# A change to a kernel

A Trainium2 kernel in raw Bass. Each change is traced through the code before it is run; then its result is given, and at the end why.

## The inputs

From the reference program:

~~~python
D_MODEL = 1024
BATCH = 1
SEQ = 256
DEPTH = 1
GRID_W = 64
CTX_LEN = 256
N_MIXERS = 2
N_A_LAYERS = (DEPTH + N_MIXERS - 1) // N_MIXERS
N_B_LAYERS = DEPTH // N_MIXERS
EPS = 1e-6
HG_EXPAND = 128
HG_HEADS = D_MODEL // HG_EXPAND
HG_DK = HG_EXPAND
HG_DV = D_MODEL // HG_HEADS
HG_F = HG_HEADS * HG_DK
CHUNK = 64
D_RNN = D_MODEL
LRU_BLOCKS = 4
LRU_BW = D_RNN // LRU_BLOCKS
LRU_CONV_W = 4
LRU_C = 8.0
D_FF = 2816
FFN_CONV_W = 3
RET_HEADS = 4
RET_DK = 128
RET_DV = 256
RET_CHUNK = 128
SWA_HEADS = 8
SWA_KV_HEADS = 2
SWA_DH = 64
WINDOW = 128
D_FF_2 = 4 * D_MODEL
RET_QK = RET_HEADS * RET_DK
RET_V = RET_HEADS * RET_DV
SWA_Q = SWA_HEADS * SWA_DH
SWA_KV = SWA_KV_HEADS * SWA_DH
IN_SPLITS = (RET_QK, RET_QK, RET_V, RET_V, SWA_Q, SWA_KV, SWA_KV, D_MODEL, D_MODEL)
D_IN = sum(IN_SPLITS)
SPLIT_IDX = tuple(int(i) for i in np.cumsum(IN_SPLITS)[:-1])
_drawn_inputs = setup_inputs
def setup_inputs(seed=0):
    out = dict(first_inputs(seed))
    for name, value in second_inputs(seed + 1).items():
        if name != "x":
            out[name + "_2"] = value
    return out
def setup_inputs(seed=0):
    import zlib
    import numpy as np
    out = dict(_drawn_inputs(seed))
    spreads = {}
    factors = {'hg_lb_logits': 8.0,
     'hg_gnorm': 2.758,
     'ffn_conv_b': 2.94,
     'sinks_2': 3.299,
     'post_mix_norm_2': 3.718,
     'pre_mlp_norm_2': 12.264,
     'post_mlp_norm_2': 15.99}
    for name, (base, spread) in spreads.items():
        noise = np.random.default_rng([zlib.crc32(name.encode()), seed]).standard_normal(out[name].shape)
        drawn = base * np.exp(spread * noise) if base else spread * noise
        out[name] = __import__('jax').numpy.asarray(drawn.astype(out[name].dtype))
    for name, factor in factors.items():
        out[name] = (out[name] * factor).astype(out[name].dtype)
    return out
~~~

## The kernel

This version passes the check below. Parts that the changes do not touch are left out, as marked.

~~~python
from contextlib import ExitStack
import numpy as np
import concourse.bass as bass
from concourse import mybir
F32 = mybir.dt.float32
F32R = mybir.dt.float32r
I32 = mybir.dt.int32
ACT = mybir.ActivationFunctionType
ALU = mybir.AluOpType
AX = mybir.AxisListType.X
P = 128
D = 1024
KT = D // P
T = 256
TC = 2 * T
# ... lines 16 to 18 left out
ADA = 6 * KT
# ... lines 20 to 23 left out
HEADS = 8
# ... lines 25 to 38 left out
N_HEAD = KT
N_HOUT = N_HEAD + 4 * HEADS
N_FFN = N_HOUT + KT
N_IN2 = N_FFN + 3 * JF
# ... lines 43 to 58 left out
CON = {"ident": 0, "ones": P, "scan": 2 * P, "decay": 2 * P + 2 * TC, "dist": 2 * P + 2 * TC + 3 * P * R_HEADS}
# ... lines 60 to 62 left out
def constants():
# ... lines 64 to 66 left out
    scan = np.ones(TC, np.float32)
# ... lines 68 to 95 left out
HOUT_BANKS = (0, 1, 2, 4)
# ... lines 97 to 115 left out
def ffn_first(j):
    return N_FFN + (2 * j if j < 2 else 3 * j - 2)
def mlp_first(j):
    return N_MLP + (j if j < 2 else 2 * j - 2)
class Chunk:
    def __init__(self, base, m=0, i=0, per=0):
        assert per % RING == 0
        self.n = i * per + (base + m)
        self.slot = (base + m) % RING
        self.round = i * (per // RING) + (base + m) // RING
        self.least = base + m
def build(nc, tok_in, cc_in, ada_in, stream_in, par_in, con_in, msk_in, sink_in, post_mix_in, post_mlp_in, out):
    ctx = ExitStack()
    with ctx:
# ... lines 130 to 132 left out
        def S(name):
            if name not in sems:
                sems[name] = ctx.enter_context(nc.semaphore(name))
            return sems[name]
# ... lines 137 to 144 left out
        xres = sb("xres", KT * T)
        tok = sb("tok", KT * TC)
        wide = sb("wide", KT * TC)
        h_hi = sb("h_hi", KT * TC, F32R)
        h_lo = sb("h_lo", KT * TC, F32R)
        y_hi = sb("y_hi", KT * T, F32R)
        y_lo = sb("y_lo", KT * T, F32R)
        small = sb("small", 480)
        arena = sb("arena", ARENA)
        psum = [ctx.enter_context(nc.psum_tensor(f"bank{i}", [P, 512], F32)) for i in range(8)]
        ident = con[:, 0:P]
        ones = con[:, P:2 * P]
# ... lines 157 to 176 left out
        mod = tiny(ADA)
# ... lines 178 to 211 left out
        sc_both = wide[:, 3584:3584 + NB * P]
# ... lines 213 to 216 left out
        ones_r = y_hi[:, (KT - 2) * T:(KT - 2) * T + P]
        o_sq_hi, o_sq_lo = (y[:, (KT - 1) * T:KT * T] for y in (y_hi, y_lo))
# ... lines 219 to 221 left out
        late_sum = [xres[:, 0:D], part(D)]
        late_raw = [xres[:, D:2 * D], part(D)]
# ... lines 224 to 227 left out
        mod_rows = [xres[:, q * 512:(q + 1) * 512] for q in range(QUARTERS)]
# ... lines 229 to 242 left out
        post_mlp = xres[:, 0:D]
# ... lines 244 to 256 left out
        r_t = wide[:, 0:8 * T]
        r_sq = part(2 * T)
        r_rs = wide[:, 8 * T:(8 + R_HEADS) * T]
# ... lines 260 to 270 left out
        d1 = wide[:, 0:2 * T]
        qg_s = wide[:, 3072:3584]
        e_qe = wide[:, 512:1024]
        e_ke = wide[:, 1024:1536]
        e_qd = wide[:, 1536:2048]
        e_kd = wide[:, 2048:3072]
# ... lines 277 to 301 left out
        def hi(act, c):
            if c.least >= N_ALL:
                return
            act.wait_ge(S(f"loaded{c.slot}"), c.round * 16 + 16)
            if c.least >= RING:
                act.wait_ge(S("multiplied"), c.n - (RING - 1))
            act.activation(w_hi[c.slot][:, :], raw[c.slot][:, :], ACT.Copy).then_inc(S("split_hi"), 1)
        def lo(dve, c):
# ... lines 310 to 312 left out
            dve.tensor_tensor(w_lo[c.slot][:, :], raw[c.slot][:, :], w_hi[c.slot][:, :].bitcast(F32),
                              ALU.subtract).then_inc(S("split_lo"), 1)
        def three(pe, dst, w, cols, a_hi, a_lo, start, stop):
            hi_w, lo_w = w_hi[w][:, cols], w_lo[w][:, cols]
            pe.matmul(dst, hi_w, a_hi, start=start, stop=False, skip_group_check=True)
            pe.matmul(dst, hi_w, a_lo, start=False, stop=False, skip_group_check=True)
            return pe.matmul(dst, lo_w, a_hi, start=False, stop=stop, skip_group_check=True)
        def column_tile(pe, c, dst, width, n_tok, between=None, behind=KT // 2 - 1):
            pe.wait_ge(S("split_lo"), c.n + 1)
            for k in range(KT):
                last = three(pe, dst, c.slot, slice(k * P, k * P + P), h_hi[:, k * width:k * width + n_tok],
                             h_lo[:, k * width:k * width + n_tok], k == 0, k == KT - 1)
                if between is not None and k == behind:
                    between()
            last.then_inc(S("multiplied"), 1)
        def first_columns_late(pe, chunks, dsts, input_tiles):
            for c in chunks:
                pe.wait_ge(S("split_lo"), c.n + 1)
            for k in range(KT):
                pe.wait_ge(S("h_hi"), input_tiles + k + 1)
                for c, dst in zip(chunks, dsts):
                    for w in (w_hi, w_lo):
                        pe.matmul(dst, w[c.slot][:, k * P:k * P + P], h_hi[:, k * T:k * T + T], start=k == 0 and w is w_hi,
                                  stop=False, skip_group_check=True)
            for k in range(KT):
                pe.wait_ge(S("h_lo"), input_tiles + k + 1)
                for c, dst in zip(chunks, dsts):
                    last = pe.matmul(dst, w_hi[c.slot][:, k * P:k * P + P], h_lo[:, k * T:k * T + T], start=False,
                                     stop=k == KT - 1, skip_group_check=True)
                    if k == KT - 1:
                        last.then_inc(S("multiplied"), 1)
        def row_tile(pe, c, banks, a_hi, a_lo, first, stop, halfway=None):
            pe.wait_ge(S("split_lo"), c.n + 1)
            for m in range(KT):
                last = three(pe, psum[banks[m // 2]][:, (m % 2) * T:(m % 2) * T + T], c.slot,
                             slice(m * P, m * P + P), a_hi, a_lo, first and m % 2 == 0, stop)
                if stop and m in (1, 3, 5):
                    last.then_inc(S("bank_done"), 1)
# ... lines 351 to 356 stand in the diff
            for n in range(4):
                x, w = slice((n // 2) * P, (n // 2) * P + P), slice((n % 2) * 512, (n % 2) * 512 + 512)
                for c, (a_hi, a_lo) in zip(chunks, acts):
                    start, end = first and c is chunks[0], stop and c is chunks[-1]
                    hi_w, lo_w = w_hi[c.slot][:, w], w_lo[c.slot][:, w]
                    pe.matmul(psum[banks[n]][:, :], a_hi[:, x], hi_w, start=start, stop=False, skip_group_check=True)
                    pe.matmul(psum[banks[n]][:, :], a_hi[:, x], lo_w, start=False, stop=False, skip_group_check=True)
                    last = pe.matmul(psum[banks[n]][:, :], a_lo[:, x], hi_w, start=False, stop=end, skip_group_check=True)
                    if n == 3:
                        last.then_inc(S("multiplied"), 1)
                if stop and n < 3:
                    last.then_inc(S("bank_done"), 1)
        def wait_bank(engine, product, n_done, b):
            if b < 3:
                engine.wait_ge(S("bank_done"), 3 * product + b + 1)
            else:
                engine.wait_ge(S("multiplied"), n_done)
        def log_exp_tables(act):
            act.preload_act_table_set("natural_log_exp_and_others")
        def by_tile(x, n=KT):
            return x.rearrange("p (k t) -> p k t", k=n)
# ... lines 378 to 395 stand in the diff
        def norm_rstd(act, k, summed, bank=7, dst=rstd[:, 0:T], eps=eps):
            act.wait_ge(S("norm_summed"), summed)
            act.activation(dst, psum[bank][:, 0:T], ACT.Ln, scale=1.0 / D, bias=eps).then_inc(S("norm_rstd"), 1)
            act.wait_ge(S("norm_rstd"), 2 * k + 1)
            act.activation(dst, dst, ACT.Exp, scale=-0.5).then_inc(S("norm_rstd"), 1)
        def wait_residual(engine, update, m):
            engine.wait_ge(S("residual"), update * KT + m + 1)
        def square_residual(act, update, first=0, end=KT):
            for m in range(first, end):
                wait_residual(act, update, m)
                act.activation(wide[:, m * T:m * T + T], xres[:, m * T:m * T + T], ACT.Square).then_inc(S("norm_squares"), 1)
        normed = wide[:, KT * T:2 * KT * T]
        final_rstd = rstd[:, T:2 * T]
        weighted = normed[:, (KT - 1) * T:KT * T]
        def add_weighted_squares(dve, m):
            square = wide[:, m * T:m * T + T]
            dve.wait_ge(S("norm_squares"), KT + m + 1)
            if m == 0:
                dve.wait_ge(S("final_weights"), 2)
                dve.tensor_scalar(weighted, square, final_sq[:, 0:1], None, ALU.mult).then_inc(S("weighted"), 1)
            else:
                dve.wait_ge(S("weighted"), m)
                dve.scalar_tensor_tensor(weighted, square, final_sq[:, m:m + 1], weighted, ALU.mult,
                                         ALU.add).then_inc(S("weighted"), 1)
        def weighted_sum(pe):
            pe.wait_ge(S("weighted"), KT)
            pe.matmul(psum[0][:, 0:T], ones, weighted, start=True, stop=True).then_inc(S("norm_summed"), 1)
# ... lines 423 to 432 stand in the diff
            if m == 0:
                dve.wait_ge(S("norm_rstd"), 2 * 3)
            dve.scalar_tensor_tensor(x, x, p1("final", m), final_rstd, ALU.mult, ALU.mult).then_inc(S("residual"), 1)
        def split_h_hi(act, q, shift):
            for m in range(KT):
                act.wait_ge(S("h_full"), (q - 1) * KT + m + 1)
                x, dst = normed[:, m * T:m * T + T], h_hi[:, m * T:m * T + T]
                act.activation(dst, x, ACT.Identity, bias=shift(m)).then_inc(S("h_hi"), 1)
        def scaled_hi(act, update, m):
            x = slice(m * T, m * T + T)
            wait_residual(act, update, m)
            act.activation(h_hi[:, x], xres[:, x], ACT.Copy, scale=final_pre[:, m:m + 1]).then_inc(S("h_hi"), 1)
        def scaled_lo(dve, q, m):
            x = slice(m * T, m * T + T)
            dve.wait_ge(S("h_hi"), (q + 1) * KT + m + 1)
            dve.scalar_tensor_tensor(h_lo[:, x], xres[:, x], final_pre[:, m:m + 1], h_hi[:, x].bitcast(F32), ALU.mult,
                                     ALU.subtract).then_inc(S("h_lo"), 1)
        def norm_input(dve, q, gain, shift):
            for m in range(KT):
                dve.scalar_tensor_tensor(normed[:, m * T:m * T + T], xres[:, m * T:m * T + T], gain(m), rstd[:, 0:T],
                                         ALU.mult, ALU.mult).then_inc(S("h_full"), 1)
            for m in range(KT):
                x, dst = normed[:, m * T:m * T + T], h_lo[:, m * T:m * T + T]
                high = h_hi[:, m * T:m * T + T].bitcast(F32)
                dve.wait_ge(S("h_hi"), (q + 1) * KT + m + 1)
                dve.scalar_tensor_tensor(dst, x, shift(m), high, ALU.add, ALU.subtract).then_inc(S("h_lo"), 1)
        def add_product(dve, gain, product, n_done, banks, behind=None):
            for m in range(KT):
                if m % 2 == 0:
                    wait_bank(dve, product, n_done, m // 2)
                x = xres[:, m * T:m * T + T]
                dve.scalar_tensor_tensor(x, psum[banks[m // 2]][:, (m % 2) * T:(m % 2) * T + T], gain(m), x,
# ... lines 465 to 470 stand in the diff
            return 8 * i
        def steps_before(i):
            return 7 * i
        def square_tokens(act, i, product, n_done, banks, weight):
            for n in range(4):
                wait_bank(act, product, n_done, n)
                act.activation(by_half(wide, n), psum[banks[n]][:, :], ACT.Square,
                               accum_out=post_sum[i][:, n:n + 1]).then_inc(S("post_squares"), 1)
                if n % 2 == 1:
                    tile = n // 2
                    r = post_r[i][:, tile:tile + 1]
                    act.wait_ge(S("post_squares"), post_before(i) + n + 1)
                    act.wait_ge(S("post_step"), steps_before(i) + tile + 1)
                    act.activation(r, post_sum[i][:, n:n + 1], ACT.Ln, scale=weight(tile),
                                   bias=post_base[i][:, tile:tile + 1]).then_inc(S("post_rstd"), 1)
                    act.wait_ge(S("post_rstd"), 4 * i + 2 * tile + 1)
                    act.activation(r, r, ACT.Exp, scale=-0.5).then_inc(S("post_rstd"), 1)
        def add_post(dve, i, row, banks, base, factor):
            def scale(n):
                dve.wait_ge(S("post_squares"), post_before(i) + n + 1)
                dve.scalar_tensor_tensor(by_half(normed, n), psum[banks[n]][:, :], factor(n // 2), by_half(row, n % 2), ALU.mult,
                                         ALU.mult).then_inc(S("post_scaled"), 1)
            def add(n, parts=1):
                dve.wait_ge(S("post_scaled"), 4 * i + n + 1)
                for m in range(parts):
                    x = slice(n * 512 + m * (512 // parts), n * 512 + (m + 1) * (512 // parts))
                    dve.scalar_tensor_tensor(x_tok[:, x], normed[:, x], post_r[i][:, n // 2:n // 2 + 1],
                                             x_tok[:, x], ALU.mult, ALU.add).then_inc(S("x_new"), 1)
            def start_sum(tile):
                dve.wait_ge(S("post_squares"), post_before(i) + 2 * tile + 1)
                base(post_base[i][:, tile:tile + 1], tile).then_inc(S("post_step"), 1)
            start_sum(0)
# ... lines 503 to 515 left out
        def _(sp):
            def load(src, row, slot):
                sp.dma_start(raw[slot][:, :], src[bass.ds(row, P), :]).then_inc(S(f"loaded{slot}"), 16)
            def load_stream(i, first=0):
                for u in range(first, RING):
                    sp.wait_ge(S("split_lo"), i * RING + (u + 1 - RING))
                    load(stream_in, i * (RING * P) + u * P, u)
            sp.dma_start(cc[:, :], cc_in).then_inc(S("cc_in"), 16)
            def load_tokens(n):
                x = slice(PIECES[n] * TC, PIECES[n + 1] * TC)
# ... lines 526 to 531 left out
            def load_one(n):
                if n >= RING:
                    sp.wait_ge(S("split_lo"), n - RING + 1)
# ... lines 535 to 576 left out
            i_ffn = N_FFN // RING
# ... lines 578 to 598 left out
        def _(act):
# ... lines 600 to 607 left out
            def modulate_half(k, half):
                at, gain, shift = (k * TC, gain_l, mod) if half == 0 else (k * TC + T, gain_c, mod_c)
# ... lines 610 to 616 left out
            def square_piece(n):
                x = slice(PIECES[n] * TC, PIECES[n + 1] * TC)
                act.wait_ge(S(f"tok_in{n}"), 16)
                act.activation(wide[:, x], tok[:, x], ACT.Square).then_inc(S("tok_squares"), 1)
            def log_sum(half):
                x = slice(half * T, (half + 1) * T)
# ... lines 623 to 666 left out
            def silu_parts(h, n_done):
                act.wait_ge(S("multiplied"), n_done)
# ... lines 669 to 698 left out
            def out_hi(h):
                act.wait_ge(S("y_full"), h + 1)
                act.activation(y_hi[:, bass.ds(h * T, T)], y_f, ACT.Copy).then_inc(S("y_hi"), 1)
# ... lines 702 to 704 left out
            def head(h, at, prev, prev2):
# ... lines 706 to 719 left out
                for d in range(2):
                    act.wait_ge(S("multiplied"), at(d).n + 1)
# ... lines 722 to 739 left out
            silu_parts(HEADS - 1, N_HOUT)
            hi(act, Chunk(N_HOUT, 2))
            exps(HEADS - 1, True)
            out_squares(HEADS - 2, 1)
            hi(act, Chunk(N_HOUT, 3))
            act.wait_ge(S("late_columns"), 1)
            act.activation(late_rows, psum[6][:, :], ACT.Copy).then_inc(S("mod_rows"), 1)
            hi(act, Chunk(N_HOUT, 4))
            out_rstd(HEADS - 2, last_sum)
            hi(act, Chunk(N_HOUT, 5))
            copy_turned(2 * HEADS - 1, psum[3][:, 0:2 * P], k_dT[:, 0:2 * P])
            act.dma_start(by_tile(xres[:, :]), by_tile(tok_in)[:, :, 0:T]).then_inc(S("xres_in"), 16)
            out_hi(HEADS - 2)
            copy_turned(2 * HEADS, psum[3][:, :], k_dT[:, 2 * P:])
            hi(act, Chunk(N_HOUT, 6))
            hi(act, Chunk(N_HOUT, 7))
            out_squares(HEADS - 1, 1)
            out_rstd(HEADS - 1, last_sum)
            hi(act, Chunk(N_FFN))
            out_hi(HEADS - 1)
            hi(act, Chunk(N_FFN, 1))
            square_residual(act, 0)
            hi(act, Chunk(N_FFN, AHEAD))
            norm_rstd(act, 0, 1)
            split_h_hi(act, 1, lambda m: mod[:, 3 * KT + m:3 * KT + m + 1])
            def ffn_tile(t, p, s, n_done, has_old, between=None):
                act.wait_ge(S("multiplied"), n_done)
# ... lines 767 to 772 left out
                if between is not None:
# ... lines 774 to 777 left out
                act.activation(y_hi[:, s * T:s * T + T], u_f[p], ACT.Copy).then_inc(S("u_hi"), 1)
# ... lines 779 to 809 left out
            norm_rstd(act, 1, 2, bank=0, eps=eps_sq)
# ... lines 811 to 818 left out
            norm_rstd(act, 2, 3, bank=V_BANK, dst=final_rstd)
# ... lines 820 to 855 left out
            def ret_hi(r):
                act.wait_ge(S("r_full"), r + 1)
                x = slice(2 * r * T, 2 * (r + 1) * T)
                act.activation(y_hi[:, x], r_t[:, x], ACT.Copy).then_inc(S("r_hi"), 1)
            act.wait_ge(S("small_in"), 32)
            for t in range(TILES_IN2 + 1):
                hi(act, Chunk(N_COL, t + AHEAD))
                e = swa_at(t, 2)
                if e is not None:
# ... lines 865 to 872 left out
                if e is not None:
# ... lines 874 to 885 left out
                if r is not None:
# ... lines 887 to 907 left out
            def square_x():
                for n in range(4):
                    act.activation(by_half(wide, n), by_half(x_tok, n), ACT.Square,
                                   accum_out=x_sum[:, n:n + 1]).then_inc(S("post_squares"), 1)
            def mlp_tile(t, p, s, n_done, has_old):
                act.wait_ge(S("multiplied"), n_done)
# ... lines 914 to 917 left out
                act.activation(y_hi[:, s * T:s * T + T], u_f[p], ACT.Copy).then_inc(S("m_hi"), 1)
# ... lines 919 to 939 left out
        def _(pe):
# ... lines 941 to 963 left out
            def token_sum(m):
                pe.wait_ge(S("tok_added"), m + 1)
                pe.matmul(psum[1][:, :], ones, wide[:, 2 * m * TC:(2 * m + 1) * TC], start=m == 0, stop=m == 3,
# ... lines 967 to 972 left out
            def value_tiles(j, b, tiles):
                c, half = Chunk(j), j // 4
                k = 2 * (j % 4) + b
                hi_w, lo_w = (w[c.slot][:, b * 512:b * 512 + 512] for w in (w_hi, w_lo))
                def part(tile):
                    return psum[4 * half + tile][:, :], slice(k * TC + tile * P, k * TC + (tile + 1) * P)
# ... lines 979 to 983 left out
                pe.wait_ge(S("split_lo"), c.n + 1)
# ... lines 985 to 994 left out
            def values(j, between={}):
# ... lines 996 to 1000 left out
                last.then_inc(S("multiplied"), 1)
# ... lines 1002 to 1014 left out
            value_tiles(0, 1, [3]).then_inc(S("multiplied"), 1)
# ... lines 1016 to 1019 left out
            def add_rows(total, dst):
                for j in range(4):
                    last = pe.matmul(dst[COL * j:COL * j + COL, :], ones[:, 0:COL], total[:, j * T:j * T + T], start=True, stop=True,
# ... lines 1023 to 1032 left out
            def out_sum(h, dst):
                pe.wait_ge(S("o_squares"), 3 * (HEADS - 2) + h - (HEADS - 2) + 1)
                pe.matmul(dst, ones, o_sq, start=True, stop=True, skip_group_check=True).then_inc(S("o_summed"), 1)
            def turn_latent(bank):
                for d in range(2):
                    at = d * TC + block_at(d, 0) * P
                    last = pe.transpose(psum[bank][:, d * P:(d + 1) * P], k_d[:, at:at + P], ident)
                last.then_inc(S("k_turned"), 1)
            def turn_context(bank):
                for d in range(2):
                    for b in range(NB):
                        at = d * TC + T + b * P
                        last = pe.transpose(psum[bank][:, (2 * d + b) * P:(2 * d + b + 1) * P], k_d[:, at:at + P], ident)
                last.then_inc(S("k_turned"), 1)
            def chunk_scores(p):
                for d in range(2):
                    for b in range(NB):
                        x = d * T + b * P
                        for half in range(2):
                            for c in range(2):
                                keys = c * CH + half * HALF
                                late = half != d
                                seen = slice(x + c * CH + (half * HALF if late else 0), x + c * CH + (half * HALF + HALF if late else CH))
# ... lines 1056 to 1079 left out
            def outputs(h, p):
                pe.wait_ge(S("masked"), h * 2 + 2)
                pe.wait_ge(S("state"), h * 4 + 4)
                for b in range(NB):
                    dst = o_bank[:, b * P:(b + 1) * P]
                    pe.matmul(dst, v_cur[:, b * P:b * P + P], sc_both[:, b * P:b * P + P], start=True, stop=False,
                              skip_group_check=True)
                    for d in range(2):
                        s = block_at(d, b)
                        last = pe.matmul(dst, state[:, (2 * d + s) * P:(2 * d + s + 1) * P], q_slots(p, d)[:, b, ::2, :],
                                         start=False, stop=d == 1, skip_group_check=True)
                last.then_inc(S("o"), 1)
# ... lines 1092 to 1094 left out
            def head(h, u, at, prev, prev2):
# ... lines 1096 to 1100 left out
                column_tile(pe, at(0), psum[0][:, :], TC, TC)
                if not prev:
                    pe.wait_ge(S("v_even"), 4)
                    pe.wait_ge(S("v_odd"), 4)
                    early_columns(0)
                if prev2:
                    outputs(h - 2, u)
                def last_sum():
                    pe.wait_ge(S("qg"), h)
                    out_sum_split(h - 2, psum[2][:, T:2 * T])
                column_tile(pe, at(1), psum[1][:, :], TC, TC, last_sum if prev2 else None, KT - 3)
                if prev:
                    pe.wait_ge(S("k_far"), h * 2)
                    turn_latent(3)
                    turn_context(4)
                    if not prev2:
                        pe.wait_ge(S("v_odd"), 5)
                    chunk_scores(1 - u)
                    if prev2:
                        pe.wait_ge(S("o_n"), h - 1)
                    pe.wait_ge(S("qg"), h)
                column_tile(pe, at(2), psum[2][:, 0:T], TC, T)
                if prev:
                    key_values(h - 1)
                column_tile(pe, at(3), psum[2][:, T:2 * T], TC, T)
                if not prev:
                    pe.wait_ge(S("mod_rows"), QUARTERS + 1)
                    rows_to_columns(first_rows, psum[7]).then_inc(S("mod_columns"), 1)
            for h in range(2):
                head(h, h, lambda m: Chunk(N_HEAD, 4 * h + m), h >= 1, False)
            with pe.Fori(0, (HEADS - 2) // 2) as i:
                for u in range(2):
                    head(i * 2 + (2 + u), u, lambda m: Chunk(N_HEAD + 8, 4 * u + m, i, 8), True, True)
# ... lines 1134 to 1140 stand in the diff
            outputs(HEADS - 2, 0)
            pe.wait_ge(S("f_sigmoid"), 2 * HEADS)
            pe.wait_ge(S("qg"), HEADS)
            out_row(0)
            pe.wait_ge(S("late_summed"), LATE * HEADS)
            for g in range(LATE):
                last = add_rows(late_sum[g], psum[6][:, g * T:g * T + T])
            last.then_inc(S("late_columns"), 1)
            out_row(1)
            out_sum(HEADS - 2, psum[3][:, 0:T])
            out_row(2)
            pe.wait_ge(S("mod_rows"), QUARTERS + 2)
            rows_to_columns(late_rows, psum[6]).then_inc(S("late_columns"), 1)
            pe.wait_ge(S("k_far"), 2 * HEADS)
            pe.wait_ge(S("o_rstd"), 2 * (HEADS - 2) + 1)
            turn_latent(3)
            chunk_scores(1)
# ... lines 1158 to 1168 stand in the diff
                if first:
                    first_columns_late(pe, c, [psum[4][:, 0:T], psum[6][:, 0:T]], 2 * KT)
                    return
                if has_old:
                    pe.wait_ge(S("conv"), j * 2 - 2)
                column_tile(pe, c[0], psum[4 + p][:, 0:T], T, T)
                column_tile(pe, c[1], psum[6 + p][:, 0:T], T, T)
            def ffn_down(t, s, c, first, last):
                pe.wait_ge(S("u_lo"), t + 1)
                row_tile(pe, c, LOW_BANKS, y_hi[:, s * T:s * T + T], y_lo[:, s * T:s * T + T], first, last)
            for j in range(FFN_PEEL):
                c = ffn_first(j)
                ffn_up(j, j % 2, [Chunk(c), Chunk(c, 1)], j >= 2, j == 0)
                if j >= 2:
                    ffn_down(j - 2, (j - 2) % 4, Chunk(c, 2), j == 2, False)
            with pe.Fori(0, (JF - FFN_PEEL) // 4) as i:
                for u in range(4):
                    j = FFN_PEEL + u
                    c = [Chunk(ffn_first(FFN_PEEL), 3 * u + m, i, 12) for m in range(3)]
                    ffn_up(i * 4 + j, j % 2, c, True)
                    ffn_down(i * 4 + (j - 2), (j - 2) % 4, c[2], False, False)
            for t in range(JF - 2, JF):
                if t == JF - 2:
                    pe.wait_ge(S("u_lo"), JF - 1)
                    pe.wait_ge(S("gate_summed"), KT)
                    add_rows(gate_sum, psum[6][:, 0:T]).then_inc(S("gate_columns"), 1)
                ffn_down(t, t % 4, Chunk(N_IN2 - JF + t), False, t == JF - 1)
                if t == JF - 2:
                    pe.wait_ge(S("mod_rows"), QUARTERS + 3)
                    rows_to_columns(gate_rows, psum[6]).then_inc(S("gate_columns"), 1)
            def turn_values(t):
                pe.wait_ge(S("in2_copied"), t + 1)
                pe.wait_ge(S("norm_rstd"), 2 * 2 + 1)
# ... lines 1202 to 1210 left out
            def first_rows_late(c, banks, a_hi, a_lo):
                pe.wait_ge(S("split_lo"), c.n + 1)
                pe.wait_ge(S("h_hi"), 3 * KT + 1)
                x = [slice((n // 2) * P, (n // 2) * P + P) for n in range(4)]
                w = [slice((n % 2) * 512, (n % 2) * 512 + 512) for n in range(4)]
                for n in range(4):
                    pe.matmul(psum[banks[n]][:, :], a_hi[:, x[n]], w_hi[c.slot][:, w[n]], start=True, stop=False, skip_group_check=True)
                    pe.matmul(psum[banks[n]][:, :], a_hi[:, x[n]], w_lo[c.slot][:, w[n]], start=False, stop=False, skip_group_check=True)
                pe.wait_ge(S("h_lo"), 3 * KT + 1)
                for n in range(4):
                    last = pe.matmul(psum[banks[n]][:, :], a_lo[:, x[n]], w_hi[c.slot][:, w[n]], start=False, stop=False,
                                     skip_group_check=True)
                last.then_inc(S("multiplied"), 1)
            def merged(k):
                return h_hi[:, k * T:(k + 1) * T], h_lo[:, k * T:(k + 1) * T]
            def swa_scores(e):
# ... lines 1227 to 1231 left out
                for g in range(2):
                    rows = slice(S_DH * g, S_DH * g + S_DH)
                    pe.matmul(psum[5 + g][:, 0:P], s_q[rows, x:x + P], s_k[rows, 0:P], start=True, stop=True,
                              skip_group_check=True)
                for g in range(2):
                    rows = slice(S_DH * g, S_DH * g + S_DH)
# ... lines 1238 to 1262 left out
            def turn_x(n):
                pe.wait_ge(S("residual"), 3 * KT)
# ... lines 1265 to 1267 left out
                for j in range(4):
                    at = (4 * (n % 2) + j) * T + (n // 2) * P
                    last = pe.transpose(psum[V_BANK][:, j * P:j * P + P], xres[:, at:at + P], ident)
# ... lines 1271 to 1296 left out
            def ret_sum(r):
# ... lines 1298 to 1302 left out
                pe.matmul(psum[7][:, 0:T], ones, r_sq[:, 0:T], start=True, stop=True).then_inc(S("r_summed"), 1)
# ... lines 1304 to 1312 left out
            for t in range(TILES_IN2):
# ... lines 1314 to 1324 left out
                if swa_at(t, 0) is not None and swa_at(t, 0) % 2 == 0:
                    swa_scores(swa_at(t, 0))
                if swa_at(t, 3) is not None:
                    turn_probs(swa_at(t, 3))
                if swa_at(t, 4) is not None and swa_at(t, 4) % 2 == 1:
                    swa_values(swa_at(t, 4))
                for after, step in ((0, ret_scores), (2, ret_values), (4, ret_sum)):
                    if ret_at(t, after) is not None:
# ... lines 1333 to 1336 left out
            for k in range(4):
                x = slice((8 + k) * T, (9 + k) * T)
# ... lines 1339 to 1341 left out
            for k in range(KT):
                x = slice(k * T, (k + 1) * T)
                pe.wait_ge(S("r_lo"), k // 2 + 1)
                row_tile(pe, Chunk(N_ROUT, k), LOW_BANKS, y_hi[:, x], y_lo[:, x], k == 0, k == KT - 1)
# ... lines 1346 to 1369 left out
            def grown(s):
                return y_hi[:, s * T:s * T + T], y_lo[:, s * T:s * T + T]
# ... lines 1372 to 1384 left out
        def _(dve):
# ... lines 1386 to 1390 left out
            def columns(bank, n):
                return bank[:, 0:n * T].rearrange("p (g m j r) -> p g j m r", g=n, m=2, r=COL)[:, :, :, :, 0]
# ... lines 1393 to 1400 left out
            dve.memset(ones, 1.0)
# ... lines 1402 to 1407 left out
            def quarter(q):
                tiles = slice(2 * q, 2 * q + 2)
# ... lines 1410 to 1416 left out
                for w, dst in ((0, mod[:, 0:ADA_FIRST]), (1, mod_c)):
                    dve.tensor_tensor(by_part(dst, q), sums[:, :, :, w], b_ada, ALU.add).then_inc(S("quarter_part"), 1)
                for w, gain, scale in ((0, gain_l, mod), (1, gain_c, mod_c)):
# ... lines 1420 to 1426 left out
            def shift_half(k, half):
                dve.wait_ge(S("mod_first"), k // 2 + 1)
                dve.wait_ge(S("tok_normed"), 2 * k + half + 1)
                at, gain, shift = (k * TC, gain_l, mod) if half == 0 else (k * TC + T, gain_c, mod_c)
                dve.tensor_scalar(wide[:, at:at + T], tok[:, at:at + T], gain[:, k:k + 1], shift[:, k:k + 1], ALU.mult,
# ... lines 1432 to 1435 left out
            def low_half(k, half):
                x = slice(k * TC + half * T, k * TC + (half + 1) * T)
                dve.wait_ge(S("tok_shifted"), 2 * k + half + 1)
                dve.wait_ge(S("h_hi"), 2 * k + half + 1)
                dve.tensor_tensor(h_lo[:, x], wide[:, x], h_hi[:, x].bitcast(F32), ALU.subtract).then_inc(S("h_lo"), 1)
            def low_tokens(k):
# ... lines 1442 to 1445 left out
                x = slice(k * TC, (k + 1) * TC)
                dve.wait_ge(S("tok_shifted"), 2 * k + 2)
                dve.wait_ge(S("h_hi"), 2 * k + 2)
                dve.tensor_tensor(h_lo[:, x], wide[:, x], h_hi[:, x].bitcast(F32), ALU.subtract).then_inc(S("h_lo"), 2)
            for n, k in ((1, 0), (2, 2), (3, 4), (4, 6)):
                dve.wait_ge(S("tok_squares"), n)
                x = wide[:, k * TC:(k + 1) * TC]
                dve.tensor_tensor(x, x, wide[:, (k + 1) * TC:(k + 2) * TC], ALU.add).then_inc(S("tok_added"), 1)
# ... lines 1454 to 1497 left out
            def move_odd(first):
                for i in (first, first + 2):
                    if i % 4 < 3:
                        dve.wait_ge(S("v_bank"), i // 4 * 3 + i % 4 + 1)
                    else:
                        dve.wait_ge(S("multiplied"), 4 * (i // 4) + 4)
# ... lines 1504 to 1523 left out
            def chunks(x):
                return x.rearrange("p (c t) -> p c t", c=NCH)
            def distances(h):
                dve.wait_ge(S("scanned"), h * 2 + 2)
                for d in range(2):
                    b = chunks(b_buf[:, d * TC:d * TC + T])
                    at = CH // 2 if d == 0 else CH - 1 - CH // 2
                    dve.tensor_tensor(chunks(d1[:, d * T:(d + 1) * T]), b, b[:, :, at:at + 1].broadcast_to([P, NCH, CH]),
                                      ALU.subtract).then_inc(S("distances"), 1)
                for d in range(2):
                    b = chunks(b_buf[:, d * TC:d * TC + T])
                    at = CH - 1 if d == 0 else 0
                    dve.tensor_tensor(chunks(e_kd[:, d * TC:d * TC + T]), b[:, :, at:at + 1].broadcast_to([P, NCH, CH]), b,
# ... lines 1537 to 1540 left out
            def scale_qk(h, p, behind_keys=None):
# ... lines 1542 to 1553 left out
                if behind_keys is not None:
# ... lines 1555 to 1577 left out
            def out_lo(h):
                dve.wait_ge(S("y_hi"), h + 1)
                dve.tensor_tensor(y_lo[:, bass.ds(h * T, T)], y_f, y_hi[:, bass.ds(h * T, T)].bitcast(F32),
                                  ALU.subtract).then_inc(S("y_lo"), 1)
# ... lines 1582 to 1597 left out
            def states(h):
                dve.wait_ge(S("kv"), h + 1)
                for d in range(2):
                    dve.tensor_copy(state[:, 2 * d * P:(2 * d + 1) * P], kv_at(d, 0)).then_inc(S("state"), 1)
                for d in range(2):
                    dve.wait_ge(S("state"), h * 4 + (d + 1))
                    dve.scalar_tensor_tensor(state[:, (2 * d + 1) * P:(2 * d + 2) * P], state[:, 2 * d * P:(2 * d + 1) * P],
                                             e_pair[:, d:d + 1], kv_at(d, 1), ALU.mult, ALU.add).then_inc(S("state"), 1)
# ... lines 1606 to 1610 left out
            def head(h, u, at, prev, prev2):
# ... lines 1612 to 1623 left out
                if prev2:
                    out_lo(h - 2)
# ... lines 1626 to 1631 left out
                if prev:
                    states(h - 1)
                lo(dve, at(3 + AHEAD))
            head(0, 0, lambda m: Chunk(N_HEAD, m), False, False)
            dve.wait_ge(S("v_even"), 4)
            dve.wait_ge(S("small_in"), 32)
            dve.wait_ge(S("con_small_in"), 16)
            late = slice(ADA_FIRST, ADA_FIRST + GROUPS * KT)
            dve.wait_ge(S("mod_columns"), 2)
            dve.tensor_tensor(mod[:, late].rearrange("p (g j m) -> p g j m", g=GROUPS, m=2), columns(psum[7], GROUPS),
                              p1("b_ada", ADA_FIRST, GROUPS * KT).rearrange("p (g j m) -> p g j m", g=GROUPS, m=2), ALU.add)
            head(1, 1, lambda m: Chunk(N_HEAD, 4 + m), True, False)
            dve.tensor_copy(ones_r, ones)
            with dve.Fori(0, (HEADS - 2) // 2) as i:
                for u in range(2):
                    head(i * 2 + (2 + u), u, lambda m: Chunk(N_HEAD + 8, 4 * u + m, i, 8), True, True)
            silu_qg(HEADS - 1, 1)
            scan(HEADS - 1)
            distances(HEADS - 1)
            lo(dve, Chunk(N_HOUT, 2))
            scale_qk(HEADS - 1, 1)
            lo(dve, Chunk(N_HOUT, 3))
            out_gated(HEADS - 2, 0)
            lo(dve, Chunk(N_HOUT, 4))
            values_and_mask(HEADS - 1, True)
            dve.wait_ge(S("late_columns"), 2)
            dve.tensor_tensor(mod[:, 3 * KT:5 * KT].rearrange("p (g j m) -> p g j m", g=LATE, m=2), columns(psum[6], LATE),
                              p1("b_ada", 3 * KT, LATE * KT).rearrange("p (g j m) -> p g j m", g=LATE, m=2), ALU.add).then_inc(S("mod_all"), 1)
            dve.wait_ge(S("mod_all"), 1)
            dve.scalar_tensor_tensor(gain_2, mod[:, 4 * KT:5 * KT], 1.0, p1("norm2", 0, KT), ALU.add, ALU.mult)
            dve.tensor_tensor(final_pre, p1("final", 0, KT), p1("pre_mix", 0, KT), ALU.mult)
            dve.tensor_tensor(final_sq, p1("final", 0, KT), p1("final", 0, KT), ALU.mult).then_inc(S("final_weights"), 1)
            dve.wait_ge(S("final_weights"), 1)
# ... lines 1665 to 1680 stand in the diff
            def ffn_tile(t, p, s, between=None):
                for half in range(2):
                    z = psum[4 + 2 * half + p]
                    x = conv[p][half]
                    dve.wait_ge(S("conv_mid"), t * 2 + (1 + half))
                    dve.scalar_tensor_tensor(x[:, 1:T], z[:, 0:T - 1], p1("conv_w", t + half * JF), x[:, 1:T],
                                             ALU.mult, ALU.add).then_inc(S("conv_left"), 1)
                for half in range(2):
                    z = psum[4 + 2 * half + p]
                    x = conv[p][half]
                    dve.wait_ge(S("conv_left"), t * 2 + (1 + half))
                    dve.scalar_tensor_tensor(x[:, 0:T - 1], z[:, 1:T], p1("conv_w", t + (4 * JF + half * JF)), x[:, 0:T - 1],
                                             ALU.mult, ALU.add).then_inc(S("conv"), 1)
                dve.wait_ge(S("conv"), t * 2 + 2)
                dve.wait_ge(S("f_silu"), t + 1)
                dve.tensor_tensor(u_f[p], f_silu[p], conv[p][1], ALU.mult).then_inc(S("u_full"), 1)
                if between is not None:
                    between()
                dve.wait_ge(S("u_hi"), t + 1)
                dve.tensor_tensor(y_lo[:, s * T:s * T + T], u_f[p], y_hi[:, s * T:s * T + T].bitcast(F32),
                                  ALU.subtract).then_inc(S("u_lo"), 1)
            def gate_tile(k):
                dve.wait_ge(S(f"mod_loaded{k % 4}"), 16 * (k // 4 + 3))
                if k >= 1:
                    dve.wait_ge(S("gate_summed"), k)
                mod_row(k, gate_sum, gate_raw[k % 4], k == 0).then_inc(S("gate_summed"), 1)
            for j in range(FFN_PEEL):
                c = ffn_first(j)
                if j >= 1:
                    lo(dve, Chunk(c, AHEAD))
                lo(dve, Chunk(c, 1 + AHEAD))
                if j >= 1:
                    ffn_tile(j - 1, (j - 1) % 2, (j - 1) % 4)
# ... lines 1714 to 1727 left out
            dve.tensor_tensor(mod[:, 5 * KT:6 * KT].rearrange("p (g j m) -> p g j m", g=1, m=2), columns(psum[6], 1),
# ... lines 1729 to 1734 left out
            add_product(dve, lambda m: mod[:, 5 * KT + m:5 * KT + m + 1], 1, N_IN2, LOW_BANKS, low_behind)
# ... lines 1736 to 1750 left out
            def evacuate(t):
                dve.wait_ge(S("multiplied"), N_COL + t + 1)
# ... lines 1753 to 1785 left out
            def softmax_norm(e):
# ... lines 1787 to 1792 left out
                for x, b in ((slice(0, P), 0), (slice(P, 3 * P), 1)):
# ... lines 1794 to 1804 left out
            def ret_gate(r):
                dve.wait_ge(S("r_squares"), r + 1)
                x = slice(2 * r * T, 2 * (r + 1) * T)
# ... lines 1808 to 1821 left out
            def ret_lo(r):
                x = slice(2 * r * T, 2 * (r + 1) * T)
                dve.wait_ge(S("r_hi"), r + 1)
                dve.tensor_tensor(y_lo[:, x], r_t[:, x], y_hi[:, x].bitcast(F32), ALU.subtract).then_inc(S("r_lo"), 1)
            dve.tensor_scalar(sink_neg, sink[:, :], -1.0, None, ALU.mult).then_inc(S("sink_neg"), 1)
            dve.wait_ge(S("sink_neg"), 1)
            for t in range(TILES_IN2 + 1):
# ... lines 1829 to 1839 left out
                for after, step in ((1, softmax_max), (2, softmax_norm)):
                    if swa_at(t, after) is not None:
                        step(swa_at(t, after))
                if swa_at(t, 5) is not None and swa_at(t, 5) % 2 == 1:
# ... lines 1844 to 1848 left out
                for after, step in ((1, ret_decay), (4, ret_add), (4, ret_gate), (5, ret_mean)):
                    if ret_at(t, after) is not None:
# ... lines 1851 to 1869 left out
            for m in range(KT + 2):
# ... lines 1871 to 1879 left out
                if m >= 2:
                    x = slice((m - 2) * T, (m - 1) * T)
# ... lines 1882 to 1894 left out
            for m in range(KT):
                dve.wait_ge(S("h_hi"), 4 * KT + m + 2 - m % 2)
                x = slice(m * T, m * T + T)
# ... lines 1898 to 1910 left out
            def mlp_tile(t, p, s):
# ... lines 1912 to 1914 left out
                dve.tensor_tensor(y_lo[:, s * T:s * T + T], u_f[p], y_hi[:, s * T:s * T + T].bitcast(F32),
# ... lines 1916 to 1952 left out
def kernel(**inputs):
# ... lines 1954 to 1973 left out
    r_q, r_k, r_v, r_g, s_q, s_k, s_v, g_r, g_s = (w2[:, i:j] for i, j in zip(edges[:-1], edges[1:]))
# ... lines 1975 to 2002 left out
~~~

## The check

Each version is built for the chip and then run in the instruction-level simulator with its race detector on. The run must end, and the outputs must be finite and agree with the reference within bounds. A version can fail by a data race, a semaphore race, a deadlock, NaN or inf, wrong values, a read of memory that it has not written, or a refusal by the build. The simulator fills memory that was never written with NaN and refuses most reads of bytes that still belong to an earlier tile.

## Change 1, to the kernel above

~~~diff
--- before.py
+++ after.py
@@ -351,6 +351,17 @@
                 if halfway is not None and m == KT // 2 - 1:
                     halfway()
             last.then_inc(S("multiplied"), 1)
+        def last_rows(pe, chunks, banks, acts):
+            for c in chunks:
+                pe.wait_ge(S("split_lo"), c.n + 1)
+            for m in range(KT):
+                for c, (a_hi, a_lo) in zip(chunks, acts):
+                    last = three(pe, psum[banks[m // 2]][:, (m % 2) * T:(m % 2) * T + T], c.slot,
+                                 slice(m * P, m * P + P), a_hi, a_lo, False, c is chunks[-1])
+                    if m == KT - 1:
+                        last.then_inc(S("multiplied"), 1)
+                if m in (1, 3, 5):
+                    last.then_inc(S("bank_done"), 1)
         def row_tokens(pe, chunks, banks, acts, first, stop):
             for c in chunks:
                 pe.wait_ge(S("split_lo"), c.n + 1)
@@ -378,18 +389,17 @@
         def over_tiles(x, n=KT):
             return x.rearrange("p (o t) -> p o t", o=1).broadcast_to([P, n, x.shape[1]])
         def norm_sum(pe, bank=7):
-            for m in (0, 1, 2, 3, 4, 6):
-                if m < 4:
+            for m in (0, 2, 4, 6, 7):
+                if m < 6:
+                    pe.wait_ge(S("plain"), m // 2 + 1)
+                else:
                     pe.wait_ge(S("norm_squares"), m + 1)
-                else:
-                    pe.wait_ge(S("plain"), m // 2 - 1)
-                last = pe.matmul(psum[bank][:, 0:T], ones, wide[:, m * T:m * T + T], start=m == 0, stop=m == 6)
+                last = pe.matmul(psum[bank][:, 0:T], ones, wide[:, m * T:m * T + T], start=m == 0, stop=m == 7)
             last.then_inc(S("norm_summed"), 1)
-        def pair_squares(dve):
-            for m in (4, 6):
-                dve.wait_ge(S("norm_squares"), m + 2)
-                x = wide[:, m * T:m * T + T]
-                dve.tensor_tensor(x, x, wide[:, (m + 1) * T:(m + 2) * T], ALU.add).then_inc(S("plain"), 1)
+        def pair_squares(dve, m):
+            dve.wait_ge(S("norm_squares"), m + 2)
+            x = wide[:, m * T:m * T + T]
+            dve.tensor_tensor(x, x, wide[:, (m + 1) * T:(m + 2) * T], ALU.add).then_inc(S("plain"), 1)
         def keep_clock(pe, bank, n):
             for _ in range(n):
                 pe.matmul(psum[bank][:, 0:P], ones, ones, start=True, stop=True, skip_group_check=True)
@@ -423,10 +433,10 @@
         def add_plain_squares(dve, m):
             dve.wait_ge(S("norm_squares"), KT + m + 1)
             if m >= 2:
-                dve.wait_ge(S("plain"), 2 + m - 1)
+                dve.wait_ge(S("plain"), 3 + m - 1)
             dve.tensor_tensor(wide[:, 0:T], wide[:, 0:T], wide[:, m * T:m * T + T], ALU.add).then_inc(S("plain"), 1)
         def plain_sum(pe):
-            pe.wait_ge(S("plain"), 2 + KT - 1)
+            pe.wait_ge(S("plain"), 3 + KT - 1)
             pe.matmul(psum[V_BANK][:, 0:T], ones, wide[:, 0:T], start=True, stop=True).then_inc(S("norm_summed"), 1)
         def scale_residual(dve, m):
             x = xres[:, m * T:m * T + T]
@@ -465,6 +475,12 @@
                                          ALU.mult, ALU.add).then_inc(S("residual"), 1)
                 if behind is not None and m >= 2:
                     behind(m - 2)
+        def add_out(dve, m):
+            if m % 2 == 0:
+                wait_bank(dve, 0, N_FFN, m // 2)
+            x = xres[:, m * T:m * T + T]
+            dve.scalar_tensor_tensor(x, psum[HOUT_BANKS[m // 2]][:, (m % 2) * T:(m % 2) * T + T],
+                                     mod[:, 2 * KT + m:2 * KT + m + 1], x, ALU.mult, ALU.add).then_inc(S("residual"), 1)
         def by_half(x, n):
             return x[:, n * 512:n * 512 + 512]
         def post_before(i):
@@ -1134,7 +1150,7 @@
             def out_row(k, halfway=None):
                 pe.wait_ge(S("y_lo"), k + 1)
                 row_tile(pe, Chunk(N_HOUT, k), HOUT_BANKS, y_hi[:, k * T:k * T + T], y_lo[:, k * T:k * T + T],
-                         k == 0, k == KT - 1, halfway)
+                         k == 0, False, halfway)
             def turn_last_context():
                 pe.wait_ge(S("k_dT"), 2 * HEADS - 1)
                 turn_context(3)
@@ -1158,11 +1174,12 @@
             out_row(3, turn_last_context)
             pe.wait_ge(S("mod_all"), 1)
             key_values(HEADS - 1)
-            out_row(4)
-            outputs(HEADS - 1, 1)
-            out_row(5, lambda: out_sum(HEADS - 1, psum[3][:, 0:T]))
-            out_row(6)
-            out_row(7)
+            out_row(4, lambda: outputs(HEADS - 1, 1))
+            out_sum(HEADS - 1, psum[3][:, 0:T])
+            out_row(5)
+            pe.wait_ge(S("y_lo"), KT)
+            last_rows(pe, [Chunk(N_HOUT, k) for k in (KT - 2, KT - 1)], HOUT_BANKS,
+                      [tuple(y[:, k * T:k * T + T] for y in (y_hi, y_lo)) for k in (KT - 2, KT - 1)])
             norm_sum(pe)
             keep_clock(pe, HOUT_BANKS[0], IDLE)
             def ffn_up(j, p, c, has_old, first=False):
@@ -1665,16 +1682,25 @@
             dve.tensor_scalar(final_sq, final_sq, EPS, None, ALU.add).then_inc(S("final_weights"), 1)
             lo(dve, Chunk(N_HOUT, 5))
             out_lo(HEADS - 2)
+            states(HEADS - 1)
             lo(dve, Chunk(N_HOUT, 6))
-            states(HEADS - 1)
             lo(dve, Chunk(N_HOUT, 7))
             out_gated(HEADS - 1, 1)
+            out_lo(HEADS - 1)
             lo(dve, Chunk(N_FFN))
-            out_lo(HEADS - 1)
+            dve.wait_ge(S("xres_in"), 16)
+            add_out(dve, 0)
+            add_out(dve, 1)
             lo(dve, Chunk(N_FFN, 1))
-            dve.wait_ge(S("xres_in"), 16)
-            add_product(dve, lambda m: mod[:, 2 * KT + m:2 * KT + m + 1], 0, N_FFN, HOUT_BANKS)
-            pair_squares(dve)
+            add_out(dve, 2)
+            add_out(dve, 3)
+            pair_squares(dve, 0)
+            add_out(dve, 4)
+            add_out(dve, 5)
+            pair_squares(dve, 2)
+            pair_squares(dve, 4)
+            add_out(dve, 6)
+            add_out(dve, 7)
             lo(dve, Chunk(N_FFN, AHEAD))
             dve.wait_ge(S("norm_rstd"), 2 * 1)
             norm_input(dve, 1, lambda m: gain_2[:, m:m + 1], lambda m: mod[:, 3 * KT + m:3 * KT + m + 1])
~~~

### Trace

1. Hunks in order.
 - `last_rows` is new: two chunks swept per column block m, touching the four banks in `banks`, with increments of `bank_done` and `multiplied`.
 - `norm_sum` now reads blocks 0, 2, 4, 6, 7 of `wide`. `pair_squares` takes one m. The `plain` offsets go from 2 to 3.
 - `add_out` is new: one residual block from HOUT_BANKS (0, 1, 2, 4) into `xres`.
 - `out_row` never stops. On PE, `outputs(HEADS-1)` moves into row 4's halfway point, `out_sum` moves ahead of row 5, and rows 6 and 7 become `last_rows`.
 - On DVE, `states(7)` moves ahead of `lo` of N_HOUT+6, `out_lo(7)` moves ahead of `lo(N_FFN)`, and adds and pairs interleave.

2. Numbers. KT=8 and HEADS=8, so N_HEAD=8, N_HOUT=40 and N_FFN=48. `per` values of 8 and 12 must divide by RING, so RING is 4 or a divisor of it; 4 is used below. Chunks 46 and 47 then sit in slots 2 and 3.

3. Does `last_rows` accumulate correctly? `first` is False, so every `three` has start=False. Row 0 set start on even m only, which clears the bank; the odd half then overwrites on clear bits and later rows add. For each m, chunk 46 runs and then chunk 47, each with its own `acts` pair. `stop` comes only with `c is chunks[-1]`, on the last matmul of each block. Each block gets all eight rows exactly once.

4. Counts from `last_rows`. `bank_done` rises at m=1, 3, 5, to 1, 2, 3. Row 7's old increments are gone because `out_row(7)` is gone: `last_rows` runs that row. `wait_bank(dve, 0, 48, b)` asks for 1, 2, 3 and then `multiplied` >= 48. Both chunks increment `multiplied` at m=7, 46 first and then 47, giving 47 and 48. Product 1 still starts at 4.

5. Can a slot be overwritten early? `hi` of chunk 50 (slot 2) waits for `multiplied` >= 47, which chunk 46's own last matmul posts. Chunk 51 waits for 48. The Trainium skill's tensor engine page says matmuls start and complete in program order, so that increment covers the earlier reads of the slot.

6. PSUM conflict between `add_out` and PE? At `bank_done`=1, PE has finished bank 0 and works on bank 1. DVE's blocks 0 and 1 read bank 0 only. For m=6, bank 4 is read after 48. `norm_sum` writes bank 7. `keep_clock` writes bank 0, but follows a wait for `norm_squares` >= 8, whose squares waited for all eight `residual` steps. No overlap remains.

7. Does moving `outputs(7)` into row 4 wait on something that waits on row 4? Its waits are `masked` >= 16 and `state` >= 32. `values_and_mask(7)` precedes on DVE. `states(7)` needs `kv` >= 8, posted by `key_values(7)` before row 4. Ahead of it on DVE are `lo` of chunk 45, where `hi` needs `multiplied` >= 42 (row 1), and `out_lo(6)`, which needs `out_hi(6)` on ACT. That follows `copy_turned` 15, fed by `turn_latent(3)`, which PE issues before row 3. None needs row 4.

8. Could `outputs(7)` disturb the open groups? It uses start=True in `o_bank`, whose number is in lines left out. The same matmuls stood between rows 4 and 5 of the passing kernel, when all four HOUT groups were equally open, so a shared bank would already have destroyed sums there. `o_bank`'s earlier readers: PE's `out_sum(6)` waited for ACT's squares, and DVE's `out_gated(6)` is followed by `out_lo(6)`, which depends on `y_full`, before `states(7)` posts `state`.

9. Is `out_sum(7)` before row 5 a stall? It waits for `o_squares` >= 18+1+1=20, from ACT's `out_squares(7)`. ACT first does `hi` 46 (`multiplied` >= 43) and `hi` 47 (>= 44, row 3), then needs `o`, posted inside row 4. No need of row 5. Its bank 3 held the turned context, and those reads precede ACT's squares in ACT's FIFO; `out_rstd(6)` was waited for through `o_rstd` >= 13.

10. Rest of the chain. ACT: `out_rstd(7)`, then `hi` 48 (`multiplied` >= 45, row 4; raw slot freed by `split_lo` >= 45), then `out_hi(7)`, which needs `out_gated(7)`. DVE reaches that after `lo` 46 and `lo` 47. `out_lo(7)` posts `y_lo` 8, then `lo` 48. PE's `last_rows` waits for `split_lo` 47 and 48 and `y_lo` 8, all posted. The order of `lo` calls is still 45 to 50, so the counts keep their meaning. The guard lines of `lo` are left out but that function is unchanged.

11. `lo` 49 stands between `add_out(1)` and `add_out(2)`. It needs `hi` 49 on ACT, which needs `multiplied` >= 46 (row 5) and a load gated by `split_lo` >= 46 (chunk 45). ACT issues it before `square_residual`, so no circle.

12. Squares and pairs. `pair_squares(0)` waits for `norm_squares` 2, needing `residual` 1 and 2; four adds are done. `pair_squares(2)` wants 4, also added. `pair_squares(4)` wants 6, and adds 4 and 5 were issued before it. Then adds 6 and 7. `lo` 50 comes last, while ACT's `hi` 50 follows all eight squares. The DVE never waits on an add behind itself.

13. `norm_sum`: m=0, 2, 4 wait for `plain` 1, 2, 3; m=6 and 7 wait for `norm_squares` 7 and 8. Sum = (0+1)+(2+3)+(4+5)+6+7, with start at 0 and stop at 7. Later, seven plain adds follow the base of 3: m=2 waits for 4, and `plain_sum` waits for 10. Consistent.

14. Is `wide` rewritten while pairs still read it? ACT's next squares follow `norm_rstd`, which waits for `norm_summed`, which followed `plain` 3; blocks 1, 3, 5 are therefore read. `y_lo` block 7 (also `o_sq_lo`) has its writer order unchanged apart from `lo(48)`.

15. Operands: `add_out` has one PSUM tensor input with a scalar column of `mod` and an SBUF residual, as in `add_product`, so the rule of one PSUM tensor input in the Trainium skill's PSUM page holds. `mod[2*KT..]` is written by DVE far earlier, with many waits between. `xres_in` is waited for before the first add.

16. Weighing: counts, flags, slots and the cross-engine chain all close. The riskiest new access is DVE reading bank 0 while PE still sweeps the others, closed by `if m in (1, 3, 5): last.then_inc(S("bank_done"), 1)` on the last chunk's matmul. The residue is unseen lines that might use `plain` or another shared count. The forecast is that the version passes.

Verdict before the run: it passes the check (chance of passing: 88 in 100).

### Result

The version passed the check.

## Why change 1 passed

A near version failed with a data race:

~~~text
PsumBankConflict: PSUM bank conflict (core 0): DVE READ(bank0) and the earlier PE WRITE(bank0) both use PSUM bank 0, partitions 0-31, and nothing orders them: the earlier instruction is PE instruction #1550 and engine DVE is only synchronized with PE instructions through #1544.
Prior Instruction I-3293 :  PE Matmult out=[dt.float32@bank0_set+256:[[512, 128], [1, 256]]] in=[dt.float32r@y_hi_set+1792:[[2048, 128], [1, 256]], dt.float32r@w_lo3_set+128:[[1024, 128], [1, 128]]] start_tensor_calc=False stop_tensor_calc=True tile_size=(128, 128) tile_position=(0, 0)  update:S[out_tile]++1
[cut]
~~~

From that version to this one (the hunks that bear on the fault; 3 others are left out):

~~~diff
--- before.py
+++ after.py
@@ -361,6 +361,6 @@
                     if m == KT - 1:
                         last.then_inc(S("multiplied"), 1)
-                if m < KT - 1:
-                    last.then_inc(S("out_tile"), 1)
+                if m in (1, 3, 5):
+                    last.then_inc(S("bank_done"), 1)
         def row_tokens(pe, chunks, banks, acts, first, stop):
             for c in chunks:
@@ -380,5 +380,5 @@
         def wait_bank(engine, product, n_done, b):
             if b < 3:
-                engine.wait_ge(S("bank_done"), 3 * (product - 1) + b + 1)
+                engine.wait_ge(S("bank_done"), 3 * product + b + 1)
             else:
                 engine.wait_ge(S("multiplied"), n_done)
@@ -474,8 +477,6 @@
                     behind(m - 2)
         def add_out(dve, m):
-            if m < KT - 1:
-                dve.wait_ge(S("out_tile"), m + 1)
-            else:
-                dve.wait_ge(S("multiplied"), N_FFN)
+            if m % 2 == 0:
+                wait_bank(dve, 0, N_FFN, m // 2)
             x = xres[:, m * T:m * T + T]
             dve.scalar_tensor_tensor(x, psum[HOUT_BANKS[m // 2]][:, (m % 2) * T:(m % 2) * T + T],
~~~

The easiest place to break is the overlap of `add_out` on DVE with `last_rows` on PE. Two column blocks share each bank: m=0 and m=1 both lie in bank 0. `if m in (1, 3, 5):` posts `bank_done` only after the odd block's last matmul. `add_out` calls `wait_bank(dve, 0, N_FFN, m // 2)` at even m, so it waits for `bank_done` 1, 2, 3 and then `multiplied` 48, when the whole bank is finished. The odd add follows that wait on DVE.

The near version posted `out_tile` per block, and `add_out` waited for `m + 1`. After `out_tile` 1, DVE could read bank 0's first half while PE wrote its second. The message names that pair: a DVE read of bank 0, and PE #1550, which writes `bank0_set+256` from `y_hi_set+1792` (row 7) and `w_lo3`. DVE was ordered only through #1544, six matmuls earlier, which is one block (two chunks of three).

The deciding rule is in the message and in the Trainium skill's PSUM page: two engines conflict by bank and 32-partition quadrant, even at disjoint columns.

On a chip. No chip run of this version is shown, and a pass in the simulator leaves that open.

The trace in hindsight. The forecast was right. Step 6 decided it: "At `bank_done`=1, PE has finished bank 0", and step 16 named the same access as riskiest, with the line that the near version lacks. One word in step 16 is wrong: the access is not new. In the kernel before the change, `row_tile` already posted `bank_done` at m=1, 3, 5 of row 7, and `add_product` waited for it through `wait_bank`, so DVE could read bank 0 while PE swept the others. The other steps hold. Recounted: `multiplied` 47 and 48, `o_squares` 20, `state` 32, `plain` 3 then 10. Step 8 rests on the left-out `o_bank`, and leans on the earlier passing order. Steps 10 and 12 take `AHEAD` as 2, whose value is left out. Step 15 rests on the left-out `ADA_FIRST` and names no wait for `mod`. The message's `w_lo3` with row 7 confirms slot 3 for chunk 47 in step 2. The pass settles these doubts for the simulator only.

To carry over. When a consumer on another engine is moved to start as soon as part of a matmul sweep is done, check that its wait covers every write to the whole PSUM bank it reads, not only the columns it reads.
